# A change to a kernel

A Trainium2 kernel in Tile. Each change is traced through the code before it is run; then its result is given, and at the end why.

## The inputs

From the reference program:

~~~python
D_MODEL = 1024
BATCH = 1
SEQ = 256
DEPTH = 2
N_HEADS = 16
HEAD_DIM = D_MODEL // N_HEADS
CONV_WIDTH = 31
D_FF = ((8 * D_MODEL // 3) + 127) // 128 * 128
N_EXPERTS = 8
TOP_K = 2
Q_BLOCK = 128
EPS = 1e-6
N_A_LAYERS = (DEPTH + 1) // 2
N_B_LAYERS = DEPTH - N_A_LAYERS
N_DENSE = (DEPTH + 1) // 2
N_MOE = DEPTH // 2
FORGET_BIAS_MEAN = 2.0
DEPTH_2 = 1
HEAD_DIM_2 = 64
MIX_WIDTH = D_MODEL
ATT_HEADS = 8
GDN_HEADS = 8
ATT_WIDTH = ATT_HEADS * HEAD_DIM_2
GDN_WIDTH = GDN_HEADS * HEAD_DIM_2
MOBA_BLOCK = 256
MOBA_TOPK = 3
MOBA_QCHUNK = 32
GDN_CHUNK = 64
CONV_WIDTH_2 = 4
D_FF_2 = 4 * D_MODEL
REL_BUCKETS = 32
REL_MAX_EXACT = 16
REL_MAX_DIST = 128
IN_SIZES = [ATT_WIDTH, ATT_WIDTH, ATT_WIDTH, 3 * GDN_WIDTH, GDN_WIDTH, GDN_HEADS, GDN_HEADS]
IN_COLS = sum(IN_SIZES)
_drawn_inputs = setup_inputs
def setup_inputs(seed=0):
    out = dict(first_inputs(seed))
    for name, value in second_inputs(seed + 1).items():
        if name != "x":
            out[name + "_2"] = value
    return out
def setup_inputs(seed=0):
    import zlib
    import numpy as np
    out = dict(_drawn_inputs(seed))
    spreads = {}
    factors = {}
    for name, (base, spread) in spreads.items():
        noise = np.random.default_rng([zlib.crc32(name.encode()), seed]).standard_normal(out[name].shape)
        drawn = base * np.exp(spread * noise) if base else spread * noise
        out[name] = __import__('jax').numpy.asarray(drawn.astype(out[name].dtype))
    for name, factor in factors.items():
        out[name] = (out[name] * factor).astype(out[name].dtype)
    return out
~~~

## The kernel

This version passes the check below. Parts that the changes do not touch are left out, as marked.

~~~python
from contextlib import ExitStack
import concourse.bass as bass
import concourse.tile as tile
from concourse import mybir
from concourse._compat import with_exitstack
F32 = mybir.dt.float32
F32R = mybir.dt.float32r
I32 = mybir.dt.int32
AF = mybir.ActivationFunctionType
ALU = mybir.AluOpType
AX = mybir.AxisListType
P = 128
T = 256
D = 1024
# ... lines 15 to 17 left out
NE = 8
# ... lines 19 to 23 left out
EPS = 1e-6
NEG = -1.0e30
MX = mybir.AluOpType.max
def _const_tables():
    import numpy as np
    p = np.arange(P)
    eye = np.eye(P, dtype=np.float32)
    cols = {}
    parts = []
    pos = 0
    def put(name, a):
        nonlocal pos
        a = np.ascontiguousarray(a, dtype=np.float32).reshape(P, -1)
        cols[name] = (pos, pos + a.shape[1])
        parts.append(a)
        pos += a.shape[1]
    put("ident", eye)
    put("flip", eye[::-1])
    put("ones", np.ones((P, P)))
    put("tri", p[:, None] <= p[None, :])
    put("stri", p[:, None] < p[None, :])
    put("caus", np.where(p[None, :] <= p[:, None], 0.0, NEG))
    put("causT", np.where(p[None, :] >= p[:, None], 0.0, NEG))
    put("iota", np.tile(p[None, :], (P, 1)))
    ind = np.zeros((P, 8, 16))
# ... lines 49 to 52 left out
    e = np.arange(NE)
    put("low", np.tile((e[None, :] < e[:, None]).reshape(1, 64), (P, 1)))
    put("qsc", np.where(p < 8, 0.125, 1.0)[:, None])
    put("eps", np.full((P, 1), EPS))
    nmain = pos
    lv = {}
    lpos = 0
    lparts = []
    for s in (1, 2, 4, 8, 16, 32, 64):
        m = ((p[:, None] // (2 * s)) == (p[None, :] // (2 * s))) & ((p[:, None] // s) % 2 == 0) & (
            (p[None, :] // s) % 2 == 1)
        for nm, a in ((("m", s), m), (("mT", s), m.T)):
            if nm[0] == "m" and s > 1:
                continue
            lv[nm] = (lpos, lpos + P)
            lparts.append(a.astype(np.float32))
            lpos += P
    d = 255 - np.arange(384)
    dd = np.maximum(d, 0)
    import math
    large = 16 + (np.log(np.maximum(dd, 1).astype(np.float32) / np.float32(16)) / np.float32(math.log(128 / 16))
                  * np.float32(16)).astype(np.int32)
    large = np.minimum(large, 31)
    bucket = np.where(dd < 16, dd, large)
# ... lines 77 to 89 stand in the diff
    nc = tc.nc
    pe, act, dve, pool = nc.tensor, nc.scalar, nc.vector, nc.gpsimd
    cpool = ctx.enter_context(tc.tile_pool(name="consts", bufs=1))
    wpool = ctx.enter_context(tc.tile_pool(name="wstream", bufs=4))
    apool = ctx.enter_context(tc.tile_pool(name="acts", bufs=22))
# ... lines 95 to 102 left out
    def b4(s, dt=F32, cols=1024):
        return apool.tile([P, cols], dt, tag="b4", name=nm(s))
    def bank(s, tag="mm"):
        return psum.tile([P, 512], F32, tag=tag, name=nm(s))
    def wk(s, cols, dt=F32, rows=P):
        if cols <= 256:
            return kpool.tile([rows, cols], dt, tag="t1", name=nm(s), bufs=7)
        assert cols <= 518
        return kpool.tile([rows, cols], dt, tag="t2", name=nm(s), bufs=9)
    def sm(s, cols, rows=P, bufs=None):
        return spool.tile([rows, cols], F32, tag=s, name=nm(s), **({"bufs": bufs} if bufs else {}))
    def f(ap):
        return ap.bitcast(F32)
    def v3(t, n):
        return t.rearrange("p (a b) -> p a b", b=n)
    def mm(o, l, r, start, stop):
        pe.matmul(o, l, r, start=start, stop=stop, skip_group_check=True)
# ... lines 120 to 123 left out
    def tt(o, a, b, op, eng=None):
        return (eng or dve).tensor_tensor(out=o, in0=a, in1=b, op=op)
    def stt(o, a, s, b, op0, op1, **kw):
        return dve.scalar_tensor_tensor(o, a, s, b, op0=op0, op1=op1, **kw)
    def ts(o, a, s1, s2, op0, op1=None, eng=None):
        if op1 is None:
            (eng or dve).tensor_scalar(o, a, s1, None, op0=op0)
        else:
            (eng or dve).tensor_scalar(o, a, s1, s2, op0=op0, op1=op1)
    def split(hi, lo, src, eng=None):
        act.activation(hi, src, AF.Copy)
        tt(lo, src, f(hi), ALU.subtract, eng)
    nmain = _MAIN.shape[1]
    cm = cpool.tile([P, nmain + _NVEC], F32, name="cm")
    nc.sync.dma_start(cm[:, 0:P], ins["c_main"][:, 0:P])
    xs = []
    for tb in range(2):
        t = b4("x")
        nc.sync.dma_start(t, ins["x"][tb * P:(tb + 1) * P, :])
        xs.append(t)
    nc.sync.dma_start(cm[:, nmain:], ins["vecs"])
# ... lines 145 to 147 left out
    ident = C("ident")
# ... lines 149 to 156 left out
    def late(fn):
        if anchor[0] is None:
            return fn()
        with tc.issue_after(anchor[0]):
            return fn()
    def bc4(s, name):
        t = b4(s)
        late(lambda: bcast_load(t, ins["rows"][_ROWS.index(name):_ROWS.index(name) + 1, :], D))
        return t
    smalls = cpool.tile([P, 40], F32, name="smalls")
    def load_rest():
        nc.sync.dma_start(cm[:, P:nmain], ins["c_main"][:, P:])
        nc.sync.dma_start(smalls, bass.AP(tensor=ins["smalls"].tensor, offset=ins["smalls"].offset,
                                          ap=[[0, P], [1, 40]]))
    def bc_small(name):
        o, n = _SMALL[name]
        return smalls[:, o:o + n]
# ... lines 174 to 182 stand in the diff
            hi = wpool.tile([P, CV], F32R, tag="whi", name=nm("whi"), bufs=HL_BUFS)
            lo = wpool.tile([P, CV], F32R, tag="wlo", name=nm("wlo"), bufs=HL_BUFS)
            split(hi, lo, raw[:, c:c + CV], e)
            for j in range(0, CV, n):
                H.append(hi[:, j:j + n])
                L.append(lo[:, j:j + n])
        return H, L
    def wcols(w, c, eng=None):
        return wload(w[c], 256, eng)
    def wrows(w, c, eng=None):
        return wload(w[c], D, eng)
    def lin_feat(ps_, W, hT):
        for nb in range(2):
            for k in range(KD):
                mm3(ps_[:, nb * T:(nb + 1) * T],
                    (W[0][k][:, nb * P:(nb + 1) * P], W[1][k][:, nb * P:(nb + 1) * P]),
                    (hT[0][k], hT[1][k]), k == 0, k == KD - 1)
    def lin_small(w, n, hT, R, scale=1.0):
        raw = wpool.tile([P, 2048], F32, tag="raw", name=nm("raw"), bufs=RAW_BUFS)
        nc.sync.dma_start(raw[:, :D], w)
        hi = wpool.tile([P, CV], F32R, tag="whi", name=nm("whi"), bufs=HL_BUFS)
        lo = wpool.tile([P, CV], F32R, tag="wlo", name=nm("wlo"), bufs=HL_BUFS)
        split(hi, lo, raw[:, :D])
        ps_ = bank("psm")
        for k in range(KD):
            c = slice(k * P, (k + 1) * P)
            mm3(ps_[:, :T], (hi[:, c], lo[:, c]), (hT[0][k], hT[1][k]), k == 0, k == KD - 1)
        o = wk("smo", T, rows=32)
        stt(o[:n], ps_[:n, :T], scale, R()[:n], ALU.mult, ALU.mult)
        return o
    def lin_tok(ps_, W, hT, n=256):
        for tb in range(2):
            for k in range(KD):
                s = slice(tb * P, (tb + 1) * P)
                mm3(ps_[:, tb * n:(tb + 1) * n], (hT[0][k][:, s], hT[1][k][:, s]),
                    (W[0][k], W[1][k]), k == 0, k == KD - 1)
    def lin_rows(acc, W, kt, first):
        for i in range(2):
            for tb in range(2):
                s = slice(tb * P, (tb + 1) * P)
                for nh in range(2):
                    c = slice(nh * 512, (nh + 1) * 512)
                    mm3(acc[tb][nh], (kt[i][0][:, s], kt[i][1][:, s]), (W[0][i][:, c], W[1][i][:, c]),
                        first and i == 0, False)
    def new_acc():
        return [[bank("acc", "acc") for _ in range(2)] for _ in range(2)]
    def rsqrt_mean(ss, tb, scale=1.0 / D):
        vv = sm("var", 1, bufs=4)
        ts(vv, ss, scale, EPS, ALU.mult, ALU.add)
        r = sm(f"rstd{tb}", 1)
        anchor[0] = pool.tensor_tensor(out=r, in0=vv, in1=mhalf, op=ALU.pow).ins
        return r
    def square_sum(ss, src):
        j = b4("junk")
        act.activation(j[:, :src.shape[-1]], src, AF.Square, accum_out=ss)
    def hT_tiles(s):
        hi = [b4(s + "hi", F32R) for _ in range(2)]
        lo = [b4(s + "lo", F32R) for _ in range(2)]
        return hi, lo
    def hT_view(hi, lo):
        return ([v3(hi[k // 4], T)[:, k % 4, :] for k in range(KD)],
                [v3(lo[k // 4], T)[:, k % 4, :] for k in range(KD)])
    class Feed:
        def __init__(self, *gains):
            self.gains, self.views, self.wait, self.rs, self.bc = gains, None, [], [None, None], {}
            self.early, self.pre = [], []
        def piece(self, tb, half, x):
            if self.views is None:
                self.views = [hT_view(*hT_tiles("h")) for _ in self.gains]
            ps_ = bank("tr", "acc")
            for i in range(4):
                pe.transpose(ps_[:, i * P:(i + 1) * P], x[:, half * 512 + i * P:half * 512 + (i + 1) * P], ident)
            self.convert(0, tb, half, ps_)
            self.wait += [(g, tb, half, ps_) for g in range(1, len(self.gains))]
            if half == 1:
                self.stat(tb, x)
# ... lines 259 to 270 stand in the diff
            return self.pre.pop(0) if self.pre else make()
        def whole(self, x):
            ss = [sm("ss", 1, bufs=4) for _ in range(2)]
            for tb in range(2):
                square_sum(ss[tb], x[tb])
            xn = [b4("xn") for _ in range(2)]
            for tb in range(2):
                r = rsqrt_mean(ss[tb], tb)
                ts(xn[tb], x[tb], r, None, ALU.mult)
            self.views = [hT_view(*hT_tiles("h"))]
            hi, lo = self.views[0]
            for k in range(KD):
                if k % 2 == 0:
                    ps_ = bank("tr", "acc")
# ... lines 285 to 293 stand in the diff
            self.wait = []
        def stat(self, tb, x):
            ss = sm("ss", 1, bufs=4)
            square_sum(ss, x)
            self.rs[tb] = rsqrt_mean(ss, tb)
        def R(self, scale=1.0):
            if scale not in self.bc:
                if "ps" not in self.bc:
                    self.bc["ps"] = bank("rb")
                    for tb in range(2):
                        mm(self.bc["ps"][:, tb * P:(tb + 1) * P], self.rs[tb].to_broadcast([P, P]), ident, True, True)
                t = kpool.tile([P, T], F32, tag="R", name=nm("R"), bufs=2)
                act.activation(t, self.bc["ps"][:, :T], AF.Copy, scale=scale)
                self.bc[scale] = t
            return self.bc[scale]
        def R2(self, scale=1.0):
            return self.R(scale)[:, None, :].to_broadcast([P, 2, T])
    def gain_of(name, off=0):
        return lambda k: V(name, off + k)
    def finish(acc, W, kt, first, done):
        todo = []
        for tb in range(2):
            s = slice(tb * P, (tb + 1) * P)
            for nh in range(2):
                c = slice(nh * 512, (nh + 1) * 512)
                for i in range(2):
                    mm3(acc[tb][nh], (kt[i][0][:, s], kt[i][1][:, s]), (W[0][i][:, c], W[1][i][:, c]),
                        first and i == 0, i == 1)
                for d in todo:
                    done(*d)
                todo = [(tb, nh)]
        done(*todo[0])
    def add_residual(acc, x, nxt):
        new = [b4("x") for _ in range(2)]
        def done(tb, nh):
            c = slice(nh * 512, (nh + 1) * 512)
            tt(new[tb][:, c], acc[tb][nh], x[tb][:, c], ALU.add)
            if nxt:
                nxt.piece(tb, nh, new[tb])
        return new, done
    def add_normed(acc, g, x, nxt):
        new = [b4("x") for _ in range(2)]
        mg = [b4("mg") for _ in range(2)]
        ss = [sm(f"pss{tb}", 2) for tb in range(2)]
        def done(tb, nh):
            c = slice(nh * 512, (nh + 1) * 512)
# ... lines 340 to 355 stand in the diff
        e = sm("sp_e", n, rows, bufs=1)
        act.activation(e, ab, AF.Exp, scale=-1.0)
        z = sm("sp_z", n, rows, bufs=1)
        ts(z, e, 2.0, None, ALU.add)
        dve.reciprocal(out=z, in_=z)
        tt(z, z, e, ALU.mult)
        z2 = sm("sp_z2", n, rows, bufs=1)
        tt(z2, z, z, ALU.mult)
        a = sm("sp_acc", n, rows, bufs=1)
        ts(a, z2, 1.0 / 17, None, ALU.mult)
        for c in (15, 13, 11, 9, 7, 5, 3):
            stt(a, a, 1.0 / c, z2, ALU.add, ALU.mult)
        stt(a, a, 1.0, z, ALU.add, ALU.mult)
        m = sm("sp_m", n, rows, bufs=1)
        ts(m, y, 0.0, None, MX)
        stt(dst, a, 2.0, m, ALU.mult, ALU.add)
    gfin, mixc = [None], {}
    def mixer_consts(step):
        if step == 0:
            gfin[0] = bc4("gfin", "final_norm")
            ohn = mixc["ohn"] = apool.tile([32, 768], F32, tag="b4", name="ohn")
            late(lambda: pool.dma_start(ohn, ins["c_oh"]))
            mixc["rb"] = sm("rb", 8, 32, bufs=1)
# ... lines 379 to 388 stand in the diff
            tt(r1, p1[:8, :384], ohn[:8, 384:768], ALU.add)
            scr = dpool.tile([8, 384], F32, name="relscr")
            pool.dma_start(scr, r1)
            sa = scr[:, :]
            mixc["tmp"] = [b4("reltmp") for _ in range(2)]
            for i in range(2):
                pool.dma_start(v3(mixc["tmp"][i], 256), bass.AP(tensor=sa.tensor, offset=sa.offset + i * 4 * 384,
                                                                ap=[[1, P], [384, 4], [1, 256]]))
        else:
            mixc["rel"] = [b4("relB") for _ in range(2)]
            for i in range(2):
                for c in range(2):
# ... lines 401 to 416 stand in the diff
    CONV1 = ((2, "dve", 3, CW), (3, "dve", 3, CW), (6, "pe", 0, CW), (7, "pe", 0, CW), (5, "dve", 0, 14), (5, "pe", 14, CW))
    def conv_block(x, feed, nxt):
        hT = feed.views[0]
        w_in = ins["conv_w_in"]
        us = [b4("u", cols=2 * (CPAD + T)) for _ in range(4)]
# ... lines 422 to 426 left out
        for i in range(4):
            ps_ = [bank("pa"), bank("pg")]
            for j in range(2):
                lin_feat(ps_[j], feed.take(lambda: wcols(w_in, 4 * j + i, W_IN_ENG[2 * i + j])), hT)
            for c in range(2):
# ... lines 432 to 434 left out
                taken = stt(uv[cb][:, CPAD:], ps_[0][:, c * T:(c + 1) * T], V("conv_b_in", cb), sg, ALU.add, ALU.mult)
# ... lines 436 to 438 left out
        def conv(cb, kind, j0, j1):
            bias = V("conv_b_dw", cb)
            if kind == "pe":
                pc = bank("pc")
                for j in range(j0, j1):
                    dg = wk("diag", P)
                    act.activation(dg, ident, AF.Copy, scale=dw(j, cb))
                    mm(pc[:, :T], dg, uv[cb][:, j:j + T], j == j0, j == j1 - 1)
                if cb in begun:
                    last.append(lambda: tt(cv[cb], cv[cb], pc[:, :T], ALU.add))
                else:
                    act.activation(cv[cb], pc[:, :T], AF.Identity, bias=bias)
            elif kind == "pool":
                for g in range(j0, j1, 4):
# ... lines 453 to 459 left out
                    else:
                        tt(sum_[:, :n * T], sum_[:, :n * T], pr[:, :n * T], ALU.add, pool)
                tt(sum_[:, :512], sum_[:, :512], sum_[:, 512:], ALU.add, pool)
                last.append(lambda cb=cb, s=sum_, b=bias: stt(cv[cb], s[:, :T], b, s[:, T:512], ALU.add, ALU.add))
# ... lines 464 to 479 left out
    def conv_tail(x, cv, co, nxt):
# ... lines 481 to 493 left out
        for tb in range(2):
# ... lines 495 to 497 left out
        hi, lo = hT_tiles("c")
# ... lines 499 to 505 left out
        for tb in range(2):
# ... lines 507 to 510 left out
        acc = new_acc()
        new, done = add_residual(acc, xb, nxt)
# ... lines 513 to 515 left out
    def ffn_block(x, feed, nxt):
        hT = feed.views[0]
        wg, wu, wd = ins["ffn_w_gate"], ins["ffn_w_up"], ins["ffn_w_down"]
        acc = new_acc()
        n = FF // 256
        new, done = add_residual(acc, x, nxt)
        pend = None
        def down(c, kt):
            if c < n - 1:
                lin_rows(acc, wrows(wd, c), kt, c == 0)
            else:
                W = wrows(wd, c)
# ... lines 528 to 530 left out
        for c in range(n):
            pg, pu = bank("pg"), bank("pu")
# ... lines 533 to 539 left out
            hi = wk("fhi", 512, F32R)
            lo = wk("flo", 512, F32R)
# ... lines 542 to 547 left out
    def att_scores(hp, qT, kT, add_bias, mask_of):
        res = []
        for j in range(2):
# ... lines 551 to 557 left out
            sc = wk("sc", 384)
            mx = sm("mx", 2)
            m0, m1 = mask_of(h)
            dve.tensor_tensor_reduce(out=sc[:, 0:P], in0=ps_[:, 0:P], in1=m0, scale=1.0, scalar=-3.0e38,
                                     op0=ALU.add, op1=MX, accum_out=mx[:, 0:1])
            dve.tensor_tensor_reduce(out=sc[:, P:], in0=ps_[:, P:P + T], in1=m1, scale=1.0, scalar=-3.0e38,
                                     op0=ALU.add, op1=MX, accum_out=mx[:, 1:2])
            ts(mx, mx, -1.0, None, ALU.mult)
# ... lines 566 to 569 left out
            ts(sc[:, 0:P], sc[:, 0:P], se[:, 0:1], None, ALU.mult)
            ts(sc[:, P:], sc[:, P:], se[:, 1:2], None, ALU.mult)
            res.append(sc)
        return res
    def att_values(hp, probs, vtok, ohi, olo):
        po = bank("po", "acc")
        pTs = []
        for j in range(2):
            pt = bank("pt")
            for i in range(3):
                pe.transpose(pt[:, i * P:(i + 1) * P], probs[j][:, i * P:(i + 1) * P], ident)
            pT = wk("pT", 384)
            act.activation(pT, pt[:, :384], AF.Copy)
            pTs.append(pT)
# ... lines 584 to 589 left out
    def forget_block(x, feed, nxt):
        hkv, hq = feed.views
        w_kvf = ins["w_kvf"]
        wq = ins["w_q"]
        vt = [b4("v") for _ in range(2)]
        kTt = [b4("kT") for _ in range(2)]
        qTt = [b4("qT") for _ in range(2)]
        ohi, olo = hT_tiles("o")
        oT = hT_view(ohi, olo)
        bf = bc_small("b_f")
# ... lines 600 to 608 stand in the diff
            fT = lin_small(ins["w_f"], 16, hkv, feed.R, -1.0)
            pf = bank("pf")
            for tb in range(2):
                pe.transpose(pf[:, tb * 16:(tb + 1) * 16], fT[:16, tb * P:(tb + 1) * P], ident[0:16, 0:16])
            fl = sm("fl", 32, bufs=1)
            tt(v3(fl, 16), v3(pf[:, :32], 16), bf[:, None, :].to_broadcast([P, 2, 16]), ALU.subtract)
            nls = sm("nls", 32, bufs=1)
            softplus_into(nls, fl, 32)
            n8 = wk("nls8", T)
            dve.tensor_copy(n8.rearrange("p (t c h) -> p t c h", t=2, c=8),
                            v3(nls, 16)[:, :, None, :].to_broadcast([P, 2, 8, 16]))
            return n8
        def forget_gates(nls):
# ... lines 622 to 624 left out
            mm(pc[:, T:384], n2[0], C("ones"), True, False)
            mm(pc[:, T:384], n2[1], C("tri"), False, True)
            act.activation(nlc[:, P:], pc[:, P:384], AF.Copy)
            for r in (slice(32, 64), slice(96, 128)):
                tt(nlc[r, P:], pc[r, P:384], f(nlc[r, P:]), ALU.subtract)
# ... lines 630 to 636 stand in the diff
                att_values(hp, pr, vt, oT[0][hp], oT[1][hp])
        half = lambda t, i: t[i // 2][:, (i % 2) * 512:(i % 2 + 1) * 512]
        def k_chunk(i):
            ps_ = bank("pk")
            lin_feat(ps_, feed.take(lambda: wcols(w_kvf, i)), hkv)
            tt(v3(half(kTt, i), T), v3(ps_, T), feed.R2(), ALU.mult)
            values()
        def q_chunk(i):
            ps_ = bank("pq")
            lin_feat(ps_, wcols(wq, i), hq)
            tt(v3(half(qTt, i), T), v3(ps_, T), feed.R2(0.125), ALU.mult)
            values()
        def v_chunk(i):
            ps_ = bank("pv")
            lin_tok(ps_, wcols(w_kvf, 4 + i), hkv)
            for tb in range(2):
                act.activation(vt[tb][:, i * 256:(i + 1) * 256], ps_[:, tb * 256:(tb + 1) * 256], AF.Copy,
                               scale=feed.rs[tb])
            if i == 1:
                values()
        def scores(i):
            for c in range(2):
                hp = 2 * i + c
                pend.append((hp, att_scores(hp, half(qTt, i)[:, c * T:(c + 1) * T], half(kTt, i)[:, c * T:(c + 1) * T],
# ... lines 661 to 679 left out
        acc = new_acc()
        new, done = add_residual(acc, x, nxt)
        rows_all(acc, lambda i: wrows(ins["w_o"], i), oT, done, nxt)
        return new
    NCH = FF // 256
    moe_w = [ins["moe_w_gate"], ins["moe_w_up"], ins["moe_w_down"]]
    class RouteFeed(Feed):
# ... lines 687 to 694 left out
        def piece(self, tb, half, x):
            if self.pl is None:
                self.pl = bank("pl")
            ps_ = bank("tr", "acc")
            for i in range(4):
                pe.transpose(ps_[:, i * P:(i + 1) * P], x[:, half * 512 + i * P:half * 512 + (i + 1) * P], ident)
            xt = wk("rt", 512)
            act.activation(xt, ps_, AF.Copy)
            for i in range(4):
                k = half * 4 + i
                mm(self.pl[:, tb * NE:(tb + 1) * NE], xt[:, i * P:(i + 1) * P], self.rw[:, k * NE:(k + 1) * NE],
                   k == 0, k == KD - 1)
            if half == 1:
                self.stat(tb, x)
                a, b = b4("xh", F32R), b4("xl", F32R)
                split(a, b, x, None if tb else pool)
                self.xh.append(a)
                self.xl.append(b)
    def moe_block(x, feed, nxt):
# ... lines 714 to 716 left out
        sel = sm("sel", 16, bufs=1)
        m8 = sm("m8", 16, bufs=1)
        for tb in range(2):
            c = slice(tb * NE, (tb + 1) * NE)
            stt(lg[:, c], feed.pl[:, c], rs[tb], rbias, ALU.mult, ALU.add)
            dve.max(out=m8[:, c], in_=lg[:, c])
        a = v3(lg, NE)[:, :, None, :].to_broadcast([P, 2, NE, NE])
        b = v3(lg, NE)[:, :, :, None].to_broadcast([P, 2, NE, NE])
        gt_, eq_ = wk("rk_gt", 128), wk("rk_eq", 128)
# ... lines 726 to 728 left out
        tt(v3(eq_, 64), v3(eq_, 64), C("low")[:, None, :].to_broadcast([P, 2, 64]), ALU.mult)
        tt(gt_, gt_, eq_, ALU.add)
        rk = sm("rk", 16, bufs=1)
        dve.tensor_reduce(out=v3(rk, NE), in_=g4, axis=AX.X, op=ALU.add)
        ts(sel, rk, 1.5, None, ALU.is_lt)
        pp = bank("pos")
        mm(pp[:, 0:NE], C("stri"), sel[:, 0:NE], True, True)
        mm(pp[:, NE:16], C("ones"), sel[:, 0:NE], True, False)
        mm(pp[:, NE:16], C("stri"), sel[:, NE:16], False, True)
        mm(pp[:, 16:24], C("ones"), sel[:, 0:NE], True, False)
        mm(pp[:, 16:24], C("ones"), sel[:, NE:16], False, True)
        posx = sm("posx", 16, bufs=1)
        stt(posx, pp[:, 0:16], 1.0, sel, ALU.add, ALU.mult)
        ts(posx, posx, -1.0, None, ALU.add)
        G = [b4("G", F32R) for _ in range(2)]
        def one_hot(e):
            for tb in range(2):
                ts(G[tb][:, e * P:(e + 1) * P], C("iota"), posx[:, tb * NE + e:tb * NE + e + 1], None, ALU.is_equal)
        one_hot(0)
        one_hot(1)
        ffn_gain = gain_of("ffn_norm", KD)
        def gather(G, n, hi, lo):
# ... lines 751 to 763 stand in the diff
                pe.transpose(ps_[:, tb * P:(tb + 1) * P], f(G[tb]), ident)
            for tb in range(2):
                mm(ps_[:, 256:257], f(G[tb]), rs[tb], tb == 0, tb == 1)
            act.activation(GT, ps_[:, :T], AF.Copy)
            act.activation(r, ps_[:, 256:257], AF.Copy)
        def gated(sg, pgu, r):
            act.activation(sg, pgu[:, 0:256], AF.Silu, scale=r)
            stt(sg, pgu[:, 256:512], r, sg, ALU.mult, ALU.mult)
        def scatter(acc, yhi, ylo, GT, gate, bk, after=None):
            for nh in range(2):
                cc = slice(nh * 512, (nh + 1) * 512)
                split(yhi[:, cc], ylo[:, cc], acc[nh])
            for tb in range(2):
                s = slice(tb * P, (tb + 1) * P)
                for nh in range(2):
                    cc = slice(nh * 512, (nh + 1) * 512)
                    ps_ = bk()
                    mm(ps_, GT[:, s], yhi[:, cc], True, False)
                    mm(ps_, GT[:, s], ylo[:, cc], False, True)
                    stt(x[tb][:, cc], ps_, gate(tb), x[tb][:, cc], ALU.mult, ALU.add)
                    if after:
                        after(tb, nh, x[tb])
        def overflow():
# ... lines 787 to 792 left out
            def run():
                most = nc.values_load(cint[0:1, 0:1], min_val=0, max_val=T, skip_runtime_bounds_check_because=
                                      "a count of at most 256 tokens, used in a comparison only")
                with tc.If(most > P):
                    pk = sm("pk", 32, bufs=1)
                    pk3 = v3(pk, 4)
                    for tb in range(2):
                        ts(pk3[:, :, tb], posx[:, tb * NE:(tb + 1) * NE], -float(P), None, ALU.add)
# ... lines 801 to 813 left out
                    with tc.For_i(0, NE) as ev:
# ... lines 815 to 819 left out
                        def half(w, c, h):
                            src = w[bass.ds(ev, 1)].rearrange("e c p n -> (e c) p n")[c]
                            nc.sync.dma_start(wr, src[:, h * 1024:(h + 1) * 1024])
                            split(wh, wl, wr)
                        for c in range(NCH):
# ... lines 825 to 835 left out
                            for j in range(2):
                                half(moe_w[2], c, j)
                                s = slice(j * P, (j + 1) * P)
                                for nh in range(2):
                                    cc = slice(nh * 512, (nh + 1) * 512)
# ... lines 841 to 845 left out
        def start(e):
            if e % 2 == 0:
# ... lines 848 to 850 left out
                hi, lo = [[b4("xg", F32R) for _ in range(2)] for _ in range(2)]
# ... lines 852 to 865 left out
        def down(p):
# ... lines 867 to 869 left out
            for nh in range(2):
                for j in range(2):
                    s = slice(j * P, (j + 1) * P)
                    cc = slice(nh * 512, (nh + 1) * 512)
# ... lines 874 to 881 left out
        for e in range(NE):
            for c in range(NCH):
                J = jobs[e]
                pgu = bank("pgu")
                for m in range(2):
                    W = feed.take(lambda: wcols(moe_w[m][e], c))
# ... lines 888 to 897 left out
                if (e, c) == (0, 0):
# ... lines 899 to 901 left out
                    for tb in range(2):
                        cc = slice(tb * NE, (tb + 1) * NE)
# ... lines 904 to 907 left out
                    for tb in range(2):
                        cc = slice(tb * NE, (tb + 1) * NE)
# ... lines 910 to 943 left out
    def mixer_block(x, feed, nxt):
        hT = feed.views[0]
        x = feed.base()
        w = ins["w_in_2"]
        relB, lev, hsel = mixc["rel"], mixc["lev"], mixc["hsel"]
# ... lines 949 to 956 left out
        def gdn_chunk(i):
# ... lines 958 to 963 left out
            for c in range(2):
# ... lines 965 to 967 left out
                for j in range(1, 4):
                    stt(o, p3_[:, c, j:j + T], V("conv_w_2", j * 12 + cb), o, ALU.mult, ALU.add)
            o = qkv[i // 2][:, (i % 2) * 512:(i % 2 + 1) * 512]
            act.activation(o, o, AF.Silu)
        def gate_chunk(i):
            ps_ = bank("pz")
            lin_feat(ps_, chunk(12 + i), hT)
# ... lines 975 to 977 left out
        def qk_chunk(m, i):
            ps_ = bank("paq")
            lin_feat(ps_, chunk(2 * m + i), hT)
            tt(v3((aq, ak)[m][:, i * 512:(i + 1) * 512], T), v3(ps_, T), feed.R2(1.0 if m else 0.125), ALU.mult)
        def v_chunk(i):
            ps_ = bank("pav")
            lin_tok(ps_, chunk(4 + i), hT)
            for tb in range(2):
                act.activation(av[:, tb * 512 + i * 256:tb * 512 + (i + 1) * 256], ps_[:, tb * 256:(tb + 1) * 256], AF.Copy,
                               scale=feed.rs[tb])
        gdn_chunk(2)
        abT = lin_small(ins["w_ab_2"], 16, hT, feed.R)
# ... lines 990 to 993 left out
        for tb in range(2):
            pe.transpose(pab[:, tb * 16:(tb + 1) * 16], abT[:16, tb * P:(tb + 1) * P], ident[0:16, 0:16])
# ... lines 996 to 998 left out
        tt(v3(ya, 8), pab3[:, :, 0:8], dtb[:, None, :].to_broadcast([P, 2, 8]), ALU.add)
# ... lines 1000 to 1004 left out
        stt(v3(gg, 8), v3(gg, 8), -1.0, ea[:, None, :].to_broadcast([P, 2, 8]), ALU.mult, ALU.mult)
# ... lines 1006 to 1008 left out
        pg = bank("pgc")
        for tb in range(2):
            mm(pg[:, tb * 8:(tb + 1) * 8], C("tri"), gg[:, tb * 8:(tb + 1) * 8], True, True)
        mm(pg[:, 16:24], C("ones"), gg[:, 0:8], True, True)
        mm(pg[:8, 256:384], gg[:, 0:8], C("tri"), True, True)
        mm(pg[:8, 384:512], gg[:, 8:16], C("tri"), True, True)
        ngc = sm("ngc", 16, bufs=1)
# ... lines 1016 to 1023 stand in the diff
        gdn_chunk(4)
        pn = bank("pn")
        for i in range(2):
            sq = b4("gsq")
            act.activation(sq, qkv[i], AF.Square)
            for c in range(4):
                b = i * 4 + c
                mm(pn[:16, :T], v3(C("ind"), 16)[:, b, :], sq[:, c * T:(c + 1) * T], b == 0, b == 7)
        rn = wk("rn", T, rows=16)
# ... lines 1033 to 1045 stand in the diff
        ohi, olo = [b4("ohi", F32R)], [b4("olo", F32R)]
        def mask_of(h):
            t = relB[h // 4][:, (h % 4) * T:(h % 4 + 1) * T]
            return t[:, P:T], t
        pend = []
        def att_step(hp):
            if hp < 4:
                pend.append((hp, att_scores(hp, aq[:, hp * T:(hp + 1) * T], ak[:, hp * T:(hp + 1) * T], None, mask_of)))
            if hp > 0:
                h_, pr = pend.pop(0)
# ... lines 1056 to 1058 left out
        AT = [b4("AT") for _ in range(3)]
        def gdn_scores(h):
            s = slice((h % 2) * 64, (h % 2 + 1) * 64)
            hc = slice(h * P, (h + 1) * P)
            c0 = (h // 2) * T
# ... lines 1064 to 1070 stand in the diff
            act.activation(dc[:, P:T], pb[:, P:T], AF.Exp, bias=rem[:, h:h + 1])
            act.activation(dc[:, T:384], dc[:, T:384], AF.Exp, bias=ngc[:, 8 + h:9 + h])
            p1, p2 = bank("ps1"), bank("ps2")
            mm(p1[:, 0:T], kTh[:, 0:P], kTh, True, True)
            mm(p1[:, T:512], kTh[:, 0:P], qTh, True, True)
            mm(p2[:, 0:P], kTh[:, P:T], kTh[:, P:T], True, True)
            mm(p2[:, P:T], kTh[:, P:T], qTh[:, P:T], True, True)
            for tl, o1, o2 in ((NT, 0, 0), (AT, T, P)):
                for part in range(2):
                    stt(tl[part][:, hc], p1[:, o1 + part * P:o1 + (part + 1) * P], beta[:, h:h + 1],
                        dc[:, part * P:(part + 1) * P], ALU.mult, ALU.mult)
                stt(tl[2][:, hc], p2[:, o2:o2 + P], beta[:, 8 + h:9 + h], dc[:, T:384], ALU.mult, ALU.mult)
        def v_tokens():
            for tb in range(2):
                ps_ = bank("pvt")
                for c in range(4):
                    pe.transpose(ps_[:, c * P:(c + 1) * P], qkv[2][:, c * T + tb * P:c * T + (tb + 1) * P], ident)
                act.activation(gv[:, tb * 512:(tb + 1) * 512], ps_, AF.Copy)
        Wt = [b4("Wi") for _ in range(2)]
        Vt = [b4("Vi") for _ in range(2)]
        groups = [(b, slice(g * 512, (g + 1) * 512)) for g in range(2) for b in range(2)]
        idb = ident[:, None, :].to_broadcast([P, 4, P])
        def mask4(*key):
            return LV(*key)[:, None, :].to_broadcast([P, 4, P])
# ... lines 1095 to 1098 left out
        def first_level(g):
            for b in range(2):
# ... lines 1101 to 1103 left out
                for i in range(4):
                    c = slice(i * P, (i + 1) * P)
                    pe.transpose(pt_[:, c], N[:, c], ident)
                tt(v3(Vt[b][:, cs], P), v3(pt_, P), mask4("mT", 1), ALU.mult)
                tt(v3(Vt[b][:, cs], P), idb, v3(Vt[b][:, cs], P), ALU.subtract)
                tt(v3(Wt[b][:, cs], P), v3(N, P), mask4("m", 1), ALU.mult, pool)
                tt(v3(Wt[b][:, cs], P), idb, v3(Wt[b][:, cs], P), ALU.subtract, pool)
        gv = b4("gv")
# ... lines 1112 to 1117 stand in the diff
                py = bank("pi", "acc")
                blk4(py, NT[2 * b][:, cs], Vt[b][:, cs])
                Y = wk("Y", 512)
                tt(v3(Y, P), v3(py, P), mask4("mT", s_), ALU.mult)
                Ys.append(Y)
            for (b, cs), Y in zip(groups, Ys):
                pz_ = bank("pi", "acc")
                blk4(pz_, Wt[b][:, cs], Y)
                tt(Vt[b][:, cs], Vt[b][:, cs], pz_, ALU.subtract)
            for b, cs in groups:
                pt_ = bank("pi", "acc")
                for i in range(4):
                    c = slice(cs.start + i * P, cs.start + (i + 1) * P)
                    pe.transpose(pt_[:, i * P:(i + 1) * P], Vt[b][:, c], ident)
                act.activation(Wt[b][:, cs], pt_, AF.Copy)
        Ys = []
        for b, cs in groups:
# ... lines 1135 to 1138 left out
            Y = wk("Y", 256)
            act.activation(Y[64:], py[64:, :256], AF.Copy)
            Ys.append(Y)
        for (b, cs), Y in zip(groups, Ys):
# ... lines 1143 to 1146 left out
            act.activation(W4[:64, :, 64:], v3(pz_[:64, :256], 64), AF.Copy, scale=-1.0)
        def apply(Wb, rhs):
# ... lines 1149 to 1151 left out
            u = wk("gu", 512)
            act.activation(u, ps_, AF.Copy)
            return u
        u1 = apply(Wt[0], gv[:, 0:512])
        ps_ = bank("pm21")
        for h in range(NH2):
            mm(ps_[:, h * 64:(h + 1) * 64], NT[1][:, h * P:(h + 1) * P], u1[:, h * 64:(h + 1) * 64], True, True)
        r2 = wk("gu", 512)
        tt(r2, gv[:, 512:1024], ps_, ALU.subtract)
# ... lines 1161 to 1174 left out
            dve.tensor_copy(og[:, b * T:(b + 1) * T], po[:, :T])
        pn2 = bank("pn2")
        for b in range(4):
            mm(pn2[:8, :T], v3(C("ind"), 16)[:, b, 0:8], osq[:, b * T:(b + 1) * T], b == 0, b == 3)
# ... lines 1179 to 1188 stand in the diff
        ohi.append(b4("ohi", F32R))
        olo.append(b4("olo", F32R))
        split(ohi[1], olo[1], og)
        oT = hT_view(ohi, olo)
# ... lines 1193 to 1199 stand in the diff
        return bass.AP(tensor=a.tensor, offset=a.offset, ap=[a.ap[0], [2 * P, 2], [1, P]])
    def mlp_block(x, feed, nxt):
        hT = feed.views[0]
        gp = bc4("gpost", "post_mlp_norm_2")
        wu, wd = ins["w_up_2"], ins["w_down_2"]
        acc = new_acc()
        n = FF2 // 256
        new, done = add_normed(acc, gp, x, nxt)
        pend = None
        def down(c, kt):
            if c < n - 1:
                lin_rows(acc, wrows(wd, c), kt, c == 0)
            else:
                W = wrows(wd, c)
                if nxt:
                    nxt.load()
                finish(acc, W, kt, False, done)
        for c in range(n):
            pu = bank("pu")
            lin_feat(pu, feed.take(lambda: wcols(wu, c)), hT)
            rl = wk("fsg", 512)
            stt(v3(rl, T), v3(pu, T), 0.0, feed.R2(), MX, ALU.mult)
            tt(rl, rl, rl, ALU.mult, pool)
            hi = wk("fhi", 512, F32R)
            lo = wk("flo", 512, F32R)
            split(hi, lo, rl)
            if pend:
                down(*pend)
            pend = (c, [(hi[:, j * T:(j + 1) * T], lo[:, j * T:(j + 1) * T]) for j in range(2)])
        down(*pend)
        return new
    def feed_of(st):
        fd = {"A": lambda: Feed(gain_of("mix_norm")), "B": lambda: Feed(gain_of("ffn_norm")),
              "C": lambda: Feed(gain_of("kv_norm"), gain_of("mix_norm", KD)), "D": RouteFeed,
              "F": FinalFeed, "G": lambda: Feed(gain_of("pre_mlp_norm_2"))}[st]()
        w = {"A": (), "B": (("ffn_w_gate", 0), ("ffn_w_up", 0)), "C": (("w_kvf", 0),), "D": (), "F": (("w_in_2", 8),),
             "G": (("w_up_2", 0),)}[st]
        fd.early = [lambda n=n, c=c: wcols(ins[n], c) for n, c in w]
        if st == "A":
            fd.early = [lambda: wcols(ins["conv_w_in"], 0, (dve, pool))]
        if st == "D":
            fd.early = [lambda n=n, c=c: wcols(moe_w[n][0], c) for n, c in ((0, 0), (1, 0), (0, 1))]
        return fd
    blocks = [b for b in (("A", conv_block), ("B", ffn_block), ("C", forget_block), ("D", moe_block), ("F", mixer_block),
# ... lines 1244 to 1254 left out
        for tb in range(2):
            for nh in range(2):
                feed.piece(tb, nh, x[tb])
    for i, (st, fn) in enumerate(blocks):
        nxt = feed_of(blocks[i + 1][0]) if i + 1 < len(blocks) else None
        x = fn(x, feed, nxt)
        feed = nxt
    for tb in range(2):
# ... lines 1263 to 1273 left out
def _lay_out(inputs):
    import numpy as np
    g = {k: np.asarray(v) for k, v in inputs.items()}
    def cols(w):
# ... lines 1278 to 1281 left out
    def rows(w):
# ... lines 1283 to 1323 left out
~~~

## The check

Each version is built for the chip and then run in the instruction-level simulator with its race detector on. The run must end, and the outputs must be finite and agree with the reference within bounds. A version can fail by a data race, a semaphore race, a deadlock, NaN or inf, wrong values, a read of memory that it has not written, or a refusal by the build. The simulator fills memory that was never written with NaN and refuses most reads of bytes that still belong to an earlier tile. Tile gives a tile its slot at its first write; tiles of one tag take their slots in the order in which the code first writes them, while other ready work may be reordered; a deadlock over slots is found when the kernel is built.

## Change 1, to the kernel above

~~~diff
--- before.py
+++ after.py
@@ -77,13 +77,14 @@
     oh = np.zeros((32, 2, 384), np.float32)
     oh[:, 0] = (np.arange(32)[:, None] == bucket[None, :]) * (d >= 0)[None, :]
     oh[:8, 1] = np.where(d >= 0, 0.0, NEG)[None, :]
-    sel = np.zeros((16, 8, P), np.float32)
+    sel = np.zeros((48, 8, P), np.float32)
     for b in range(8):
-        sel[2 * b, b, :64] = 1
-        sel[2 * b + 1, b, 64:] = 1
+        for r in (2 * b, 32 + 2 * b):
+            sel[r, b, :64] = 1
+            sel[r + 1, b, 64:] = 1
     main = np.concatenate(parts, axis=1)
     level = np.concatenate(lparts, axis=1)
-    return main, cols, level, lv, oh.reshape(32, 768), sel.reshape(16, 8 * P)
+    return main, cols, level, lv, oh.reshape(32, 768), sel.reshape(48, 8 * P)
 _MAIN, _COLS, _LEVEL, _LV, _OH, _SEL = _const_tables()
 @with_exitstack
 def kernel_body(ctx: ExitStack, tc: tile.TileContext, ins: dict, out: bass.AP, dbg=None, stages="ABCDEFG"):
@@ -174,9 +175,12 @@
     mhalf = cpool.tile([P, 1], F32, name="mhalf")
     dve.memset(mhalf, -0.5)
     RAW_BUFS, HL_BUFS, CV = 4, 6, 1024
-    def wload(ap, n, eng=None):
+    def wraw(ap):
         raw = wpool.tile([P, 2048], F32, tag="raw", name=nm("raw"), bufs=RAW_BUFS)
         nc.sync.dma_start(raw, ap)
+        return raw
+    def wload(ap, n, eng=None):
+        raw = ap if isinstance(ap, tile.Tile) else wraw(ap)
         H, L = [], []
         engs = eng if isinstance(eng, tuple) else (eng, eng)
         for e, c in zip(engs, range(0, 2048, CV)):
@@ -259,12 +263,11 @@
         def convert(self, g, tb, half, ps_):
             hi, lo = self.views[g]
             o = slice(tb * P, (tb + 1) * P)
-            for i in range(4):
-                k = half * 4 + i
-                src = ps_[:, i * P:(i + 1) * P]
-                gain = self.gains[g](k)
-                act.activation(hi[k][:, o], src, AF.Copy, scale=gain)
-                stt(lo[k][:, o], src, gain, f(hi[k][:, o]), ALU.mult, ALU.subtract)
+            parts = [(half * 4 + i, ps_[:, i * P:(i + 1) * P]) for i in range(4)]
+            for k, src in parts:
+                act.activation(hi[k][:, o], src, AF.Copy, scale=self.gains[g](k))
+            for k, src in parts:
+                stt(lo[k][:, o], src, self.gains[g](k), f(hi[k][:, o]), ALU.mult, ALU.subtract)
         def load(self):
             self.pre = [w() for w in self.early]
         def take(self, make):
@@ -285,9 +288,10 @@
                 o = ps_[:, (k % 2) * T:(k % 2 + 1) * T]
                 for tb in range(2):
                     pe.transpose(o[:, tb * P:(tb + 1) * P], xn[tb][:, k * P:(k + 1) * P], ident)
-                gain = self.gains[0](k)
-                act.activation(hi[k], o, AF.Copy, scale=gain)
-                stt(lo[k], o, gain, f(hi[k]), ALU.mult, ALU.subtract)
+                act.activation(hi[k], o, AF.Copy, scale=self.gains[0](k))
+                if k % 2 == 1:
+                    for j, q in ((k - 1, ps_[:, :T]), (k, o)):
+                        stt(lo[j], q, self.gains[0](j), f(hi[j]), ALU.mult, ALU.subtract)
         def rest(self):
             for w in self.wait:
                 self.convert(*w)
@@ -340,16 +344,33 @@
             square_sum(ss[tb][:, nh:nh + 1], acc[tb][nh])
             tt(mg[tb][:, c], acc[tb][nh], g[:, c], ALU.mult)
             if nh == 0:
+                ts(ss[tb][:, 0:1], ss[tb][:, 0:1], 1.0 / D, EPS, ALU.mult, ALU.add)
                 return
             sv = sm("psv", 1)
-            tt(sv, ss[tb][:, 0:1], ss[tb][:, 1:2], ALU.add)
-            r = rsqrt_mean(sv, f"p{tb}")
+            stt(sv, ss[tb][:, 1:2], 1.0 / D, ss[tb][:, 0:1], ALU.mult, ALU.add)
+            r = sm(f"rstdp{tb}", 1)
+            pool.tensor_tensor(out=r, in0=sv, in1=mhalf, op=ALU.pow)
             for h in range(2):
                 c = slice(h * 512, (h + 1) * 512)
                 stt(new[tb][:, c], mg[tb][:, c], r, x[tb][:, c], ALU.mult, ALU.add)
-                if nxt:
-                    nxt.piece(tb, h, new[tb])
+            if nxt and tb:
+                for t in range(2):
+                    for h in range(2):
+                        nxt.piece(t, h, new[t])
         return new, done
+    rsel = []
+    def row_sel():
+        if not rsel:
+            rsel.append(cpool.tile([P, 16], F32R, name="rsel"))
+            for r0 in range(0, P, 32):
+                pool.tensor_copy(rsel[0][r0:r0 + 32], ident[0:32, 0:16])
+        return rsel[0]
+    def two_parts(src, n):
+        t = wk("parts", T, F32R, rows=64)
+        pool.tensor_copy(t[0:32], ident[0:32, P - 1:P].to_broadcast([32, T]))
+        act.activation(t[0:n], src, AF.Copy)
+        tt(t[32:32 + n], src, f(t[0:n]), ALU.subtract)
+        return t[0:32 + n]
     def softplus_into(dst, y, n, rows=P):
         ab = sm("sp_a", n, rows, bufs=1)
         stt(ab, y, -1.0, y, ALU.mult, MX)
@@ -379,10 +400,12 @@
             late(lambda: pool.dma_start(mixc["rb"], ins["rel_bias_2"]))
             mixc["lev"] = b4("lev")
             late(lambda: pool.dma_start(mixc["lev"][:, :_LEVEL.shape[1]], ins["c_level"]))
-            mixc["hsel"] = apool.tile([16, 8 * P], F32, tag="b4", name="hsel")
-            late(lambda: pool.dma_start(mixc["hsel"], ins["c_sel"]))
+            mixc["hsel0"] = apool.tile([48, 8 * P], F32, tag="b4", name="hsel0")
+            late(lambda: pool.dma_start(mixc["hsel0"], ins["c_sel"]))
         elif step == 1:
             ohn = mixc["ohn"]
+            mixc["hsel"] = apool.tile([48, 8 * P], F32R, tag="b4", name="hsel")
+            pool.tensor_copy(mixc["hsel"], mixc["hsel0"])
             p1 = bank("rel")
             mm(p1[:8, :384], mixc["rb"], ohn[:, :384], True, True)
             r1 = wk("relrow", 384, rows=8)
@@ -401,16 +424,21 @@
                     p2 = bank("rel")
                     mm(p2, C("flip"), mixc["tmp"][i][:, c * 512:(c + 1) * 512], True, True)
                     act.activation(mixc["rel"][i][:, c * 512:(c + 1) * 512], p2, AF.Copy)
-    def rows_all(acc, W, hT, done, nxt):
+    def rows_all(acc, W, hT, done, nxt, ahead=()):
+        ahead = list(ahead)
         for i in range(4):
             kt = [(hT[0][2 * i + j], hT[1][2 * i + j]) for j in range(2)]
+            Wi = ahead.pop(0) if ahead else W(i)
             if i < 3:
-                lin_rows(acc, W(i), kt, i == 0)
+                lin_rows(acc, Wi, kt, i == 0)
+                if i == 1 and 1:
+                    ahead += [W(j) for j in range(2 + len(ahead), 4)]
+                    if nxt:
+                        nxt.load()
             else:
-                Wl = W(i)
-                if nxt:
+                if nxt and not 1:
                     nxt.load()
-                finish(acc, Wl, kt, False, done)
+                finish(acc, Wi, kt, False, done)
     dp = (dve, pool)
     W_IN_ENG = [dp, dp, dve, dve, pool, pool, pool, pool]
     CONV0 = ((0, "dve", 0, CW), (1, "dve", 0, CW), (4, "pool", 0, CW), (2, "dve", 0, 3), (3, "dve", 0, 3))
@@ -600,9 +628,6 @@
         cz = wk("cz", T)
         pool.memset(cz, 0.0)
         pool.tensor_copy(cz[:, P:], C("caus"))
-        sel = wk("fsel", 16, F32R)
-        for r0 in range(0, P, 32):
-            dve.tensor_copy(sel[r0:r0 + 32], ident[0:32, 0:16])
         nlc = wk("nlc", 384, F32R)
         pend = []
         def forget_logits():
@@ -630,7 +655,7 @@
             pool.tensor_copy(nlc[:, 0:P], f(nlc[:, P:T]))
         def add_bias(o, h):
             s = slice(h % 2 * 64, h % 2 * 64 + 64)
-            mm(o, sel[s, h:h + 1].to_broadcast([64, P]), nlc[s], True, False)
+            mm(o, row_sel()[s, h:h + 1].to_broadcast([64, P]), nlc[s], True, False)
         def values():
             if pend:
                 hp, pr = pend.pop(0)
@@ -751,13 +776,14 @@
             per = 512 // n
             for b in range(KD // per):
                 ps_ = bank("xg")
-                for i in range(per):
-                    k = b * per + i
-                    o = ps_[:, i * n:(i + 1) * n]
+                parts = [(b * per + i, ps_[:, i * n:(i + 1) * n]) for i in range(per)]
+                for k, o in parts:
                     for tb in range(2):
                         for w, src in enumerate((hhi, hlo)):
                             mm(o, src[tb][:, k * P:(k + 1) * P], G[tb], tb == 0 and w == 0, tb == 1 and w == 1)
+                for k, o in parts:
                     act.activation(hi[k], o, AF.Copy, scale=ffn_gain(k))
+                for k, o in parts:
                     stt(lo[k], o, ffn_gain(k), f(hi[k]), ALU.mult, ALU.subtract)
         def scatter_mat(G, GT, r, ps_):
             for tb in range(2):
@@ -1016,8 +1042,7 @@
         ts(ngc, pg[:, 0:16], -1.0, None, ALU.mult)
         rem = sm("rem", 8, bufs=1)
         tt(rem, pg[:, 16:24], ngc[:, 0:8], ALU.add)
-        gcT = wk("gcT", T, rows=8)
-        dve.tensor_copy(gcT, pg[:8, 256:512])
+        gcT = two_parts(pg[:8, 256:512], 8)
         v_chunk(0)
         gdn_chunk(1)
         gate_chunk(0)
@@ -1033,13 +1058,14 @@
         act.activation(rn, pn[:16, :T], AF.Sqrt, bias=C("eps")[:16])
         dve.reciprocal(out=rn, in_=rn)
         ts(rn, rn, C("qsc")[:16], None, ALU.mult)
+        rn = two_parts(rn, 16)
         gdn_chunk(5)
         for i in range(2):
             for c in range(0, 4, 2):
                 ps_ = bank("pbc")
                 for cc in range(2):
                     b = i * 4 + c + cc
-                    mm(ps_[:, cc * T:(cc + 1) * T], hsel[:, b * P:(b + 1) * P], rn, True, True)
+                    mm(ps_[:, cc * T:(cc + 1) * T], hsel[0:48, b * P:(b + 1) * P], rn, True, True)
                 tt(qkv[i][:, c * T:(c + 2) * T], qkv[i][:, c * T:(c + 2) * T], ps_, ALU.mult)
         qk = qkv
         gate_chunk(1)
@@ -1064,7 +1090,7 @@
             qTh = qk[0][s, c0:c0 + T]
             kTh = qk[1][s, c0:c0 + T]
             pb = bank("pdec")
-            mm(pb[:, :T], ident[0:8, h:h + 1].to_broadcast([8, P]), gcT, True, True)
+            mm(pb[:, :T], row_sel()[0:40, h:h + 1].to_broadcast([40, P]), gcT, True, True)
             dc = wk("dc", 384)
             tt(bass_pair(dc), v3(pb[:, :T], P), C("causT")[:, None, :].to_broadcast([P, 2, P]), ALU.add)
             act.activation(dc[:, 0:P], dc[:, 0:P], AF.Exp, bias=ngc[:, h:h + 1])
@@ -1112,6 +1138,8 @@
         for step in "a0 q1 g0 k1 a1 g1 t0 g2 v1 a2 g3 a3 g4 b0 g5 a4 g6 g7 b1".split():
             {"a": att_step, "g": gdn_scores, "q": lambda i: qk_chunk(0, i), "k": lambda i: qk_chunk(1, i), "v": v_chunk,
              "t": lambda i: v_tokens(), "b": first_level}[step[0]](int(step[1]))
+        raws = [wraw(ins["w_out_2"][i]) for i in range(4)]
+        ahead = [wload(raws.pop(0), D, pool) for i in range(1)]
         for s_ in (2, 4, 8, 16, 32):
             Ys = []
             for b, cs in groups:
@@ -1179,10 +1207,11 @@
         rn2 = wk("rn2", T, rows=8)
         act.activation(rn2, pn2[:8, :T], AF.Sqrt, scale=1.0 / 64, bias=C("eps")[:8])
         dve.reciprocal(out=rn2, in_=rn2)
+        rn2 = two_parts(rn2, 8)
         nwc = V("gdn_norm_w_2", 0)
         for b in range(4):
             pb = bank("pob")
-            mm(pb[:, :T], hsel[0:8, b * P:(b + 1) * P], rn2, True, True)
+            mm(pb[:, :T], hsel[0:40, b * P:(b + 1) * P], rn2, True, True)
             c = slice(b * T, (b + 1) * T)
             stt(og[:, c], og[:, c], nwc, pb[:, :T], ALU.mult, ALU.mult)
             tt(og[:, c], og[:, c], zs[:, c], ALU.mult)
@@ -1193,7 +1222,7 @@
         gp = bc4("gpost", "post_mix_norm_2")
         acc = new_acc()
         new, done = add_normed(acc, gp, x, nxt)
-        rows_all(acc, lambda i: wrows(ins["w_out_2"], i), oT, done, nxt)
+        rows_all(acc, lambda i: wload(raws.pop(0), D) if raws else wrows(ins["w_out_2"], i), oT, done, nxt, ahead)
         return new
     def bass_pair(dc):
         a = dc[:, 0:P]
~~~

### Trace

**Step 1. The diff, in order.**
- `_SEL` grows from 16 to 48 rows.
- `wload` is divided into `wraw` and `wload`, tags `raw`, `whi`, `wlo`.
- `convert`, `whole` and `gather` issue the ACT writes of `hi` ahead of the DVE writes of `lo`.
- `add_normed` folds scale and EPS into `ss`, and delays all `nxt.piece` calls to tb = 1.
- `row_sel` is new, in `consts`, [128,16] F32R. `two_parts` is new, tag `t1`, 64 rows F32R.
- `hsel0` (F32) and `hsel` (F32R) replace one `b4` tile.
- `rows_all` takes `ahead`, and calls `W(2)`, `W(3)` and `nxt.load()` after trip 1.
- `fsel` is removed, and `add_bias` uses `row_sel()`.
- `gcT`, `rn`, `rn2` become two-part operands with 40, 48, 40 rows.
- The mixer loads four `raws` and converts one before the solve loop.

**Step 2. Selector table.** For b = 0 the rows are 0, 1, 32, 33. For b = 7 they are 14, 15, 46, 47, the last of 48. The return reshapes to (48, 1024), and `hsel0` is [48, 1024]. The declaration of `c_sel` is in left-out lines. Nothing printed still has 16 rows.

**Step 3. `two_parts`: is every row of the operand written?** For n = 8, Pool writes `t[0:32]` from column 127 of `ident`, rows 0 to 31, which are all zero. ACT overwrites 0:8 with the rounded value, and DVE writes 32:40. The returned `t[0:40]` is covered. For n = 16, 0:32 and 32:48 cover 48 rows. No NaN row reaches the contraction.

Operand rules: for `gcT`, the subtract takes one PSUM input (`pg[:8, 256:512]`) and one SBUF input, so the page's limit of one PSUM tensor input on VectorE holds. For `rn` and `rn2` both SBUF inputs start at partition 0, so the different-quadrant hang described in the Trainium skill's "VectorE: DVE Perf Modes" does not arise. Pool touches only SBUF here. The Pool, ACT and DVE accesses overlap on tracked tiles, so Tile puts the waits.

**Step 4. Do the products pick the right rows?** `row_sel` holds `ident[0:32, 0:16]` at each of 0, 32, 64, 96. In `gdn_scores` with h = 0, rows 0 and 32 are one, giving hi + lo. With h = 7, rows 7 and 39 are inside 0:40. Rows 8 to 31 have zero in column h. In `rn`, b = 7 picks rows 14, 15 plus 46, 47, inside 0:48. In `rn2`, b = 3 picks 6, 7 and 38, 39, inside 0:40. Both operands are F32R in all three products, and 0 and 1 are exact in it. Rounding hi and keeping the remainder in lo leaves a small error.

In `add_bias`, `s` is 0:64 or 64:128. The contents match those of the removed `fsel`.

**Step 5. Is `rsel` written before its first read, and legally?** The call sits in the argument of `mm`, so the four copies are traced before the matmul. The list keeps the tile, and `consts` keeps its slot for the mixer. Growth is 64 bytes per partition. The copies moved from DVE to Pool, with source partitions 0:32 and destinations 32:64 and beyond. Could Pool fail to shift partitions? The GPSIMD page says a core works on its own 16 partitions for ordinary compute, but does not state a rule against differing start partitions for `tensor_copy`. This stays a residual risk. `ident` comes from a DMA rather than from a preceding Pool instruction, so the Q7 stale-read warning does not apply. PE then waits on Pool's semaphore.

**Step 6. `hsel0` and `b4` slots.** Before, the peak in step 1 held `hsel` and two `reltmp` tiles once `ohn` was done. Now the write of `hsel` finds `ohn` and `hsel0` live, which is three tiles with itself. `hsel0` is released after the copy, before `reltmp` is needed, and `ohn` after `r1`. The peak of this group stays at three. The DMA into `hsel0` precedes its only reader.

**Step 7. Reordered conversions.** In `convert`, trips i = 0..3 write `hi[k]` and then read the same `hi[k]`. In `whole`, k = 0 writes only `hi[0]`. At k = 1, pairs (0, `ps_[:, :T]`) and (1, `o`) with `o` = `ps_[:, T:2T]` are right, and k = 7 serves 6 and 7. In `gather`, can a later `start` damage an earlier group in the bank? It clears bits and not data, and each group is finished before the next starts. The sums survive.

**Step 8. `add_normed`.** Column 0 becomes s0/D + EPS, and `sv` = s1/D + that, so EPS enters once. Pool raises it to -0.5. `nh == 0` comes first for each tb by the order in `finish`. At tb = 1, h loops fill `new[1]`, and `new[0]` was filled at done(0,1). Four pieces follow, in order 00, 01, 10, 11. `stat` still runs at half 1 and renews `anchor`, so the next `late` has a valid predecessor.

The `tr` banks share tag `acc`. Their first writes come after every reader of the accumulators in code order, so they wait on nothing later.

**Step 9. `rows_all` without `ahead`: can slots lock?** `whi` has 6 buffers and a load takes 2. After trip 1, W2, W3 and E1 fill the six. For B, E2 waits for W2's release. That depends on `lin_rows` of trip 2, whose operands are W2, `kt` and `acc`; none needs E2. For D, E3 waits for W3, released by `finish`, whose `done` path uses `rt`, `tr`, `pl` and `b4` tiles and never a `whi`. Other ready work may pass a write that lacks a slot, so no cycle forms. `raw` tiles are freed by their own splits in order: W2 and W3 free theirs first, so E3 gets one.

**Step 10. The mixer.** `raws` takes 4 of 4 `raw` slots, and `ahead` frees one and holds 2 `whi`. Does any printed user of `raw` stand between here and `rows_all`? The steps a, g, q, k, v, t, b end before it, and the solve uses `wk` and `b4`; lines 1161 to 1174 are unseen. Trip 0 pops `ahead`. Trip 1 pops raw 1. Then j = 2 and 3 pop raws 2 and 3, and trips 2 and 3 use them in order. The fourth load's `whi` reuses trip 0's slots, and E for G reuses trip 1's. The index of each weight equals its `kt`. The Pool subtraction reads and writes SBUF only.

`isinstance(ap, tile.Tile)` relies on that class name. The Trainium skill does not say, and nothing printed contradicts it.

**Step 11. `t1` slots.** `gcT` was already a `t1` tile held through `gdn_scores`. `rn` and `rn2` add one brief tile each, against seven buffers, and each source dies at the subtract. `fsel` no longer takes one.

**Step 12. Weighing.** No fault has been followed to a failure. The riskiest new access is the 40 or 48 row read of a two-part tile, closed by `pool.tensor_copy(t[0:32], ...)` together with the subtract into `t[32:32 + n]`. What remains is the Pool partition shift, the class name, and slots around the early `nxt.load()`. The forecast is that the version passes.

Verdict before the run: it passes the check (chance of passing: 82 in 100).

### Result

The version deadlocked.

~~~text
DeadlockException: Deadlock detected!
Tile raw_2939_16763 (needed by I-16764, InstDMACopy from kernel.py::180) is waiting for a slot of tag 'raw' of pool 'wstream' (bufs=4); all of that tag's slots are held by raw_2935_16755, raw_2936_16757, raw_2937_16759, raw_2938_16761.
If the tiles on a line above must be live at the same time, raise bufs= for their tag or give some of them another tag.
  line 1349, in kernel: with _tile.TileContext(nc) as tc:
~~~

## Trying a fix

Step 10 left the type test in `wload` open, and that test is the fault. `raw_2935` to `raw_2938` are the four `raws`. Converting the first should name `whi` next, yet `raw_2939` follows, so `isinstance(ap, tile.Tile)` is false and `wraw` asks for a fifth slot. The repair passes the raw tile explicitly.

~~~diff
--- before.py
+++ after.py
@@ -180,6 +180,6 @@
         nc.sync.dma_start(raw, ap)
         return raw
-    def wload(ap, n, eng=None):
-        raw = ap if isinstance(ap, tile.Tile) else wraw(ap)
+    def wload(ap, n, eng=None, raw=None):
+        raw = wraw(ap) if raw is None else raw
         H, L = [], []
         engs = eng if isinstance(eng, tuple) else (eng, eng)
@@ -1140,5 +1140,5 @@
              "t": lambda i: v_tokens(), "b": first_level}[step[0]](int(step[1]))
         raws = [wraw(ins["w_out_2"][i]) for i in range(4)]
-        ahead = [wload(raws.pop(0), D, pool) for i in range(1)]
+        ahead = [wload(None, D, pool, raws.pop(0)) for i in range(1)]
         for s_ in (2, 4, 8, 16, 32):
             Ys = []
@@ -1223,5 +1223,5 @@
         acc = new_acc()
         new, done = add_normed(acc, gp, x, nxt)
-        rows_all(acc, lambda i: wload(raws.pop(0), D) if raws else wrows(ins["w_out_2"], i), oT, done, nxt, ahead)
+        rows_all(acc, lambda i: wload(None, D, raw=raws.pop(0)) if raws else wrows(ins["w_out_2"], i), oT, done, nxt, ahead)
         return new
     def bass_pair(dc):
~~~

Each of the four raw tiles is now split directly, so the mixer asks for exactly four `raw` slots and frees them at its own conversions. The later load for the next block comes after all four. The `whi` and `wlo` claims reach six and then wait only for earlier trips. Left-out mixer lines could hold another `raw` user, and a numerical or slot fault after the old deadlock could still show; both look less likely than a pass. Chance of passing: 83 in 100.

The patched version passed the check.

The pass confirms that handing over the raw tile explicitly removes the deadlock; the patched version was not run on a chip. It cures the fault, adds no order and gives up no part of the change. The three hunks were tested only together. The forecast's "exactly four `raw` slots" counts the `w_out_2` loads alone: `lin_small` and the weight chunks of the mixer ask for `raw` slots earlier. Its remark on left-out mixer lines was a guess.

## Why change 1 failed

The rule, stated by the message itself, is that a tag has only `bufs` slots and a further tile waits for a release. The copy from the first of `raws` into a fifth `raw` tile is that tile's only reader, and the other three are read only by later copies of the same kind, so none of the four slots can be released first. Before the change each `wload` made one `raw` tile, filled it from DRAM and read it in its own splits. Which class the pool returns is not printed.

On a chip. The build stops while the instructions are being ordered, so no program exists and nothing reaches a chip.

The trace in hindsight. Step 10 went wrong: "`raws` takes 4 of 4 `raw` slots, and `ahead` frees one and holds 2 `whi`". It took the true branch of `isinstance(ap, tile.Tile)` without testing the false one. It then noted that the test "relies on that class name" and closed with "nothing printed contradicts it", which rests on the absence of a rule. Step 12 kept the class name only as a leftover risk, named the 40 or 48 row read as the riskiest point, and forecast a pass, which was false.

Following the other branch needs only printed lines, and it shows that the whole version hangs on one type test. The answer to that test needs knowledge of the class that `wpool.tile` returns. In the kernel before the change no printed caller passes a loaded tile to `wload`, so the question did not arise there.

The slot counts for `whi` in steps 9 and 10 hold. The Pool partition copies that step 5 left open stand unchanged in the patched version, which passes.

To carry over. When a change lets a helper take either a DRAM view or an already loaded tile by a type test, trace both branches and count the tag's slots in each. With all `bufs` slots held, a copy from one of those tiles into a new tile of the same tag can never start if none of the other held tiles can be released before it.
